# A change to a kernel

A Trainium2 kernel in raw Bass. Each change is traced through the code before it is run; then its result is given, and at the end why.

## The inputs

From the reference program:

~~~python
D_MODEL = 1024
BATCH = 1
SEQ = 512
DEPTH = 2
N_HEADS = 8
Q_LORA = 256
KV_LORA = 128
QK_NOPE = 64
QK_ROPE = 32
QK_DIM = QK_NOPE + QK_ROPE
V_DIM = 64
ATTN_WIDTH = N_HEADS * V_DIM
ROPE_THETA = 10000.0
Q_BLOCK = 128
D_SSM = 512
GROUP_CH = 16
N_GROUPS = D_SSM // GROUP_CH
STATE = 64
DT_MIN = 0.001
DT_MAX = 0.1
D_FF = ((8 * D_MODEL + 3 * 256 - 1) // (3 * 256)) * 256
IN_COLS = Q_LORA + KV_LORA + QK_ROPE + D_SSM + 2 * D_MODEL
EPS = 1e-6
kernel_name = "mla_s5_gated_hybrid_encoder"
_drawn_inputs = setup_inputs
def setup_inputs(seed: int = 0) -> dict:
    key = jax.random.key(seed)
    ks = jax.random.split(key, 32)
    def nrm(k, shape, fan_in):
        return jax.random.normal(k, shape, jnp.float32) * (fan_in ** -0.5)
    def gain(k, shape):
        return 1.0 + 0.02 * jax.random.normal(k, shape, jnp.float32)
    L = DEPTH
    n_idx = jnp.arange(STATE, dtype=jnp.float32)
    lam_re = -0.5 + 0.01 * jax.random.normal(ks[15], (L, 2, N_GROUPS, STATE), jnp.float32)
    lam_im = math.pi * n_idx + 0.01 * jax.random.normal(ks[16], (L, 2, N_GROUPS, STATE), jnp.float32)
    log_dt = jax.random.uniform(ks[17], (L, 2, N_GROUPS), jnp.float32,
                                minval=math.log(DT_MIN), maxval=math.log(DT_MAX))
    return {
        "x": jax.random.normal(ks[0], (BATCH, SEQ, D_MODEL), jnp.float32),
        "norm1_g": gain(ks[1], (L, D_MODEL)),
        "w_in": nrm(ks[2], (L, D_MODEL, IN_COLS), D_MODEL),
        "q_lat_g": gain(ks[3], (L, Q_LORA)),
        "w_uq": nrm(ks[4], (L, Q_LORA, N_HEADS * QK_DIM), Q_LORA),
        "kv_lat_g": gain(ks[5], (L, KV_LORA)),
        "w_uk": nrm(ks[6], (L, KV_LORA, N_HEADS * QK_NOPE), KV_LORA),
        "w_uv": nrm(ks[7], (L, KV_LORA, N_HEADS * V_DIM), KV_LORA),
        "q_norm_g": gain(ks[8], (L, QK_DIM)),
        "k_norm_g": gain(ks[9], (L, QK_DIM)),
        "w_attn_up": nrm(ks[10], (L, ATTN_WIDTH, D_MODEL), ATTN_WIDTH),
        "ssm_lam_re": lam_re,
        "ssm_lam_im": lam_im,
        "ssm_log_dt": log_dt,
        "ssm_b_re": nrm(ks[11], (L, 2, N_GROUPS, STATE, GROUP_CH), 2 * GROUP_CH),
        "ssm_b_im": nrm(ks[12], (L, 2, N_GROUPS, STATE, GROUP_CH), 2 * GROUP_CH),
        "ssm_c_re": nrm(ks[13], (L, 2, N_GROUPS, GROUP_CH, STATE), 2 * STATE),
        "ssm_c_im": nrm(ks[14], (L, 2, N_GROUPS, GROUP_CH, STATE), 2 * STATE),
        "ssm_d": jax.random.normal(ks[18], (L, D_SSM), jnp.float32),
        "w_glu": nrm(ks[19], (L, D_SSM, 2 * D_MODEL), D_SSM),
        "w_o": nrm(ks[20], (L, D_MODEL, D_MODEL), D_MODEL),
        "norm2_g": gain(ks[21], (L, D_MODEL)),
        "w_ffn_gate": nrm(ks[22], (L, D_MODEL, D_FF), D_MODEL),
        "w_ffn_up": nrm(ks[23], (L, D_MODEL, D_FF), D_MODEL),
        "w_ffn_down": nrm(ks[24], (L, D_FF, D_MODEL), D_FF),
    }
def setup_inputs(seed=0):
    import zlib
    import numpy as np
    out = dict(_drawn_inputs(seed))
    spreads = {}
    factors = {'norm1_g': 7.756,
     'q_lat_g': 8.0,
     'kv_lat_g': 8.0,
     'q_norm_g': 8.0,
     'k_norm_g': 8.0,
     'ssm_lam_re': 8.0,
     'ssm_b_re': 3.269,
     'ssm_b_im': 3.287,
     'ssm_c_re': 3.261,
     'ssm_c_im': 3.247,
     'norm2_g': 2.679}
    for name, (base, spread) in spreads.items():
        noise = np.random.default_rng([zlib.crc32(name.encode()), seed]).standard_normal(out[name].shape)
        drawn = base * np.exp(spread * noise) if base else spread * noise
        out[name] = jnp.asarray(drawn.astype(out[name].dtype))
    for name, factor in factors.items():
        out[name] = (out[name] * factor).astype(out[name].dtype)
    return out
~~~

## The kernel

This version passes the check below. Parts that the changes do not touch are left out, as marked.

~~~python
from contextlib import ExitStack
import numpy as np
import concourse.bass as bass
from concourse import mybir
ALU = mybir.AluOpType
ACT = mybir.ActivationFunctionType
AX = mybir.AxisListType
F32 = mybir.dt.float32
F32R = mybir.dt.float32r
P = 128
D_MODEL, SEQ, DEPTH = 1024, 512, 2
HEADS, QK, NOPE, ROPE, VD = 8, 96, 64, 32, 64
Q_LORA, KV_LORA = 256, 128
D_SSM, GCH, STATE = 512, 16, 64
D_FF = ((8 * D_MODEL + 3 * 256 - 1) // (3 * 256)) * 256
EPS = 1e-6
THETA = 10000.0
KT = D_MODEL // P
TT = SEQ // P
QC, LC = Q_LORA // P, (Q_LORA + KV_LORA) // P
LAT = Q_LORA + KV_LORA + ROPE
HALF = ROPE // 2
PAIRS = HEADS // 2
UNITS = 2 * TT
FB = D_FF // P
CHUNK = P // GCH
NCH = SEQ // CHUNK
BLOCKS = D_SSM // P
BG = P // GCH
PG = BG // 2
C8 = PG * 2
NPW = CHUNK + 1
KW = (2 * CHUNK - 1) * GCH
HC = D_MODEL // 2
S_U, S_LAT, S_GATE, S_ATT, S_UP, S_GLU, S_WO, S_FFN, S_DOWN = 0, 4, 8, 24, 28, 32, 40, 48, 92
SLABS = 116
RING = 4
STAGES = 2
AHEAD = 3
DOWN_SLABS = 12
C32 = BLOCKS * C8
PAR = 3 * C32 + 2 * C32 * GCH
DEEP = 3
QKV = 2 * (QK + NOPE + VD)
QKC = 2 * (QK + NOPE)
GCOLS = 2 * KT + LC
SM_SCALE = 1.0 / float(np.sqrt(QK))
MAGIC = 12582912.0
TWO_PI = 2 * np.pi
PI_A, PI_B = 6.28125, 0.00193500518798828125
PI_C = TWO_PI - PI_A - PI_B
PI_IN = 3.1415925
def build(nc, xT, stream, gcols, gqk, grows, dskip, params, cmat, rope, ident_in, out):
    with ExitStack() as ctx:
        def sem(name):
            return ctx.enter_context(nc.semaphore(name))
        def sb(name, shape, dt=F32):
            return ctx.enter_context(nc.sbuf_tensor(name, shape, dt))
        X = sb("X", [P, KT, SEQ])
# ... lines 60 to 64 left out
        eps = sb("eps", [P, 1])
        gcol = sb("gcol", [P, GCOLS])
        gcol2 = sb("gcol2", [QK, 2])
        grow = sb("grow", [P, 2, ROPE])
        ctab = sb("ctab", [P, 4, TT, HALF])
        dsk = sb("dsk", [GCH, DEPTH * BLOCKS * BG])
        csb = sb("csb", [P, 2, TT, HALF])
        SS = sb("SS", [P, SEQ])
        RS = sb("RS", [P, SEQ])
        rscol = sb("rscol", [P, TT])
        lst = sb("lst", [P, 2, TT])
        kss = sb("kss", [P, TT])
# ... lines 77 to 81 left out
        KD = sb("KD", [GCH, BG * GCH])
        KR = sb("KR", [P, TT, ROPE])
        krt = sb("krt", [P, 4, TT, HALF])
        gates_at = (nc.sbuf_base + 31) // 32 * 32
        gates = sb("gates", [P, 2 * KT, SEQ])
        arena_at = (nc.sbuf_base + 31) // 32 * 32
        ARENA = 109 * 1024
        ctx.enter_context(nc.sbuf_tensor("arena", [P, ARENA // 4 + 8], F32))
        class Region:
            def __init__(self, at):
                self.at = at
            def take(self, name, shape, dt=F32):
                size = int(np.prod(shape[1:])) * 4
                size = (size + 31) // 32 * 32
                assert self.at + size <= ARENA, (name, self.at, size)
                t = nc.alloc_sbuf_tensor_at(name, shape, dt, offset=arena_at + self.at)
                self.at += size
                return t
        XGB = KT * SEQ * 4 * 2
# ... lines 101 to 110 left out
        xg2h = nc.alloc_sbuf_tensor_at("xg2h", [P, KT, SEQ], F32R, offset=gates_at)
        xg2l = nc.alloc_sbuf_tensor_at("xg2l", [P, KT, SEQ], F32R, offset=gates_at + KT * SEQ * 4)
        r = Region(XGB)
        LZ = r.take("LZ", [P, TT, LAT])
        U = r.take("U", [P, BG, NCH])
        Call = r.take("Call", [P, BLOCKS, 2, C8 * GCH])
        rot = r.take("rot", [P, 3, C32])
        pwc = r.take("pwc", [P, 2, C32, NPW])
        pwi = r.take("pwi", [P, 2, C32, CHUNK])
        BB = r.take("BB", [P, 2, C32, GCH])
        BBb = r.take("BBb", [P, 2, C8, GCH])
        tmpp = r.take("tmpp", [P, 2, C8 // 2, P])
        BPI = r.take("BPI", [P, 2, C8, P])
        work_at = r.at
        work = r.take("work", [P, 2, C8 * NPW * GCH])
        in_at = r.at
        InT = r.take("InT", [P, 2, C8, P])
        CP = r.take("CP", [P, 2, C8, NPW * GCH])
        TR = r.take("TR", [P, 2, C8, NCH])
        decay = r.take("decay", [P, C8, NCH])
        S = r.take("S", [P, 2, C8, NCH])
        Toep = r.take("Toep", [P, BG, P])
        Kf = Region(work_at).take("Kf", [GCH, BG, KW])
        r2 = Region(in_at)
        RV = r2.take("RV", [P, 2, C8 * NCH])
        RT = r2.take("RT", [P, 2, C8 * NCH])
        Yb = Region(in_at).take("Yb", [NCH, CHUNK, P])
        Yt = SS
        r2 = Region(in_at)
# ... lines 140 to 143 left out
        r2 = Region(r.at - BG * P * 4 - C8 * NCH * 8 - C8 * NCH * 12)
        lsq = r2.take("lsq", [P, TT, LAT])
        ssm_end = r.at
# ... lines 147 to 151 left out
        QW = r.take("QW", [P, TT, 2, QK])
        KW_ = r.take("KW_", [P, TT, 2, QK])
# ... lines 154 to 177 left out
        u_scr = nc.dram_tensor("u_scr", [BLOCKS, CHUNK, P, NCH], F32).ap()
        y_scr = nc.dram_tensor("y_scr", [BLOCKS, P, SEQ], F32).ap()
        ps = ctx.enter_context(nc.psum_tensor("ps", [P, 8, SEQ], F32))
# ... lines 181 to 201 left out
        lat_rms = sem("lat_rms")
        latn_ready = sem("latn_ready")
# ... lines 204 to 209 left out
        pow_ready = sem("pow_ready")
# ... lines 211 to 213 left out
        bpi_ready = sem("bpi_ready")
        cp_ready = sem("cp_ready")
        inT_ps = sem("inT_ps")
# ... lines 217 to 220 left out
        toep_loaded = sem("toep_loaded")
        v_ps = sem("v_ps")
        s_ready = sem("s_ready")
        y_done = sem("y_done")
# ... lines 225 to 265 left out
        pool_entered = sem("pool_entered")
        entered = sem("entered")
        stored = sem("stored")
        TURN = ((0, 0), (2, 1), (1, 6), (3, 7))
# ... lines 270 to 285 left out
        def _(pool):
            pool.memset(ones[:], 1.0)
            pool.memset(eps[:], EPS)
            pool.drain().then_inc(const_set, 1)
            def remainder(n, s):
                pool.wait_ge(wh_ready, n + 1)
                pool.wait_ge(slab_done, n + 1)
                pool.tensor_tensor(wl[:, s, :], stage[:, s % STAGES, :], wh[:, s, :].bitcast(F32),
                                   ALU.subtract).then_inc(wl_ready, 1)
            with pool.Fori(0, DEPTH) as l:
                for n in range(S_GATE):
                    remainder(SLABS * l + n, n % RING)
                with pool.Fori(0, BLOCKS) as b:
                    for half in range(2):
                        if half == 0:
                            pool.wait_ge(pow_ready, l + 1)
                            pool.wait_ge(inT_ps, BLOCKS * l + b + 1)
                            pool.sem_inc(pool_entered, 1)
                        c0 = C8 // 2 * half
                        sh = [P, C8 // 2, CHUNK, GCH]
                        cols = bass.ds(C8 * b + c0, C8 // 2)
                        o = [BPI[:, r, c0:c0 + C8 // 2, :].rearrange("p c (s g) -> p c s g", g=GCH) for r in range(2)]
                        w = [pwi[:, r, cols, :][:, :, :, None].broadcast_to(sh) for r in range(2)]
                        a = [BB[:, r, cols, :][:, :, None, :].broadcast_to(sh) for r in range(2)]
                        t = [tmpp[:, r].rearrange("p c (s g) -> p c s g", g=GCH) for r in range(2)]
                        pool.tensor_tensor(o[0], a[0], w[0], ALU.mult)
                        pool.tensor_tensor(o[1], a[0], w[1], ALU.mult)
                        pool.tensor_tensor(t[0], a[1], w[1], ALU.mult)
                        pool.tensor_tensor(t[1], a[1], w[0], ALU.mult)
                        pool.drain()
                        pool.tensor_tensor(o[0], o[0], t[0], ALU.subtract)
                        pool.tensor_tensor(o[1], o[1], t[1], ALU.add).then_inc(bpi_ready, 1)
                        pool.drain()
                        for j in range(2):
                            remainder(SLABS * l + S_GATE + 4 * b + (2 * half + j), 2 * half + j)
                for j in range(PAIRS):
                    remainder(SLABS * l + S_ATT + j, j)
                def normed(n):
                    pool.wait_ge(qk_inv, n + 1)
                    pool.sem_inc(pool_entered, 1)
                    r2 = [ast[:, c, :].rearrange("p (t h) -> p t h", h=2) for c in range(2)]
                    pool.tensor_tensor(QW[:], qkv[:, :, 0:2 * QK].rearrange("p t (h q) -> p t h q", h=2),
                       r2[0][:, :, :, None].broadcast_to([P, TT, 2, QK]), ALU.mult)
                    pool.tensor_tensor(KW_[:, :, :, 0:NOPE], qkv[:, :, 2 * QK:QKC].rearrange("p t (h q) -> p t h q", h=2),
                       r2[1][:, :, :, None].broadcast_to([P, TT, 2, NOPE]), ALU.mult)
                    pool.tensor_tensor(KW_[:, :, :, NOPE:QK], KR[:, :, None, :].broadcast_to([P, TT, 2, ROPE]),
                       r2[1][:, :, :, None].broadcast_to([P, TT, 2, ROPE]), ALU.mult)
                    pool.drain()
                def rotated():
                    q1, q2 = QW[:, :, :, NOPE:NOPE + HALF], QW[:, :, :, NOPE + HALF:QK]
                    cs = [ctab[:, c, :, None, :].broadcast_to([P, TT, 2, HALF]) for c in range(4)]
                    for o, a, w in ((0, q1, cs[0]), (1, q2, cs[1]), (2, q2, cs[2]), (3, q1, cs[3])):
                        pool.tensor_tensor(rt[:, o], a, w, ALU.mult)
                    pool.drain()
                    pool.tensor_tensor(q1, rt[:, 0], rt[:, 1], ALU.subtract)
                    pool.tensor_tensor(q2, rt[:, 2], rt[:, 3], ALU.add)
                    pool.drain().then_inc(qk_ready, 1)
                def v_rest(n):
                    pool.wait_ge(vh_ready, n + 1)
                    pool.tensor_tensor(vl[:], qkv[:, :, QKC:QKV], vh[:].bitcast(F32), ALU.subtract).then_inc(v_ready, 1)
                normed(PAIRS * l)
                rotated()
# ... lines 348 to 356 left out
        def _(act):
            def copy(o, i, **kw):
                return act.activation(o, i, ACT.Copy, **kw)
            def split(l, n, j):
                act.wait_ge(staged[j % STAGES], 16 * (SLABS // STAGES * l + 1) + 8 * (n - j % STAGES))
                act.wait_ge(slab_done, SLABS * l + n + 1)
                copy(wh[:, j, :], stage[:, j % STAGES, :]).then_inc(wh_ready, 1)
# ... lines 364 to 368 left out
            with act.Fori(0, DEPTH) as l:
                act.wait_ge(slab_done, RING + SLABS * l)
                act.dma_start(gcol[:], gcols[l]).then_inc(gain_loaded, 16)
                act.dma_start(gcol2[:], gqk[l]).then_inc(gain_loaded, 16)
                act.dma_start(grow[:].rearrange("p a q -> p (a q)"), grows[l]).then_inc(gain_loaded, 16)
                act.dma_start(par[:], params[l]).then_inc(par_loaded, 16)
                act.dma_start(Call[:].rearrange("p b r c -> p (b r c)"), cmat[l]).then_inc(par_loaded, 16)
                for j in range(AHEAD):
                    split(l, j, j)
                act.wait_ge(gain_loaded, 48 * l + 48)
                for k in range(KT):
# ... lines 380 to 382 left out
                    copy(xgh[:, k, :], X[:, k, :], scale=gcol[:, k:k + 1])
                    act.activation(sq[:, k % 2, :], X[:, k, :], ACT.Square).then_inc(xh_ready, 1)
                act.wait_ge(par_loaded, 32 * l + 32)
                act.activation(small[:, 0, :], par[:, 2 * C32:3 * C32], ACT.Exp).then_inc(dt_ready, 1)
# ... lines 387 to 391 left out
                act.activation(small[:, 11, :], small[:, 5, :], ACT.Sin)
                act.activation(rot[:, 2, :], small[:, 6, :], ACT.Sin).then_inc(trig_ready, 1)
                split(l, S_U + AHEAD, AHEAD)
                act.wait_ge(const_loaded, 48)
                act.wait_ge(const_set, 1)
                act.wait_ge(stat_ready, 2 * l + 1)
                act.activation(RS[:], ps[:, 4, :], ACT.Sqrt, bias=eps[:], scale=1.0 / D_MODEL).then_inc(rms_ready, 1)
                for j in range(4):
                    if j:
# ... lines 401 to 405 left out
                split(l, S_LAT + AHEAD + 3, (AHEAD + 3) % RING)
                act.wait_ge(slab_done, RING + SLABS * l + S_LAT + 4)
                act.wait_ge(rcol_ready, l + 1)
                for t in range(TT):
                    copy(LZ[:, t, :], ps[:, 4 + t, 0:LAT], scale=rscol[:, t:t + 1]).then_inc(lat_copied, 1)
                act.drain()
                for t in range(TT):
                    act.activation(lsq[:, t, 0:Q_LORA], LZ[:, t, 0:Q_LORA], ACT.Square, accum_out=lst[:, 0, t:t + 1])
                    act.activation(lsq[:, t, Q_LORA:LC * P], LZ[:, t, Q_LORA:LC * P], ACT.Square,
                                   accum_out=lst[:, 1, t:t + 1])
                    act.activation(lsq[:, t, LC * P:LAT], LZ[:, t, LC * P:LAT], ACT.Square,
                                   accum_out=kss[:, t:t + 1])
                act.drain()
                act.activation(lst[:, 0, :], lst[:, 0, :], ACT.Sqrt, bias=eps[:], scale=1.0 / Q_LORA)
                act.activation(lst[:, 1, :], lst[:, 1, :], ACT.Sqrt, bias=eps[:], scale=1.0 / KV_LORA).then_inc(lat_rms, 1)
                act.wait_ge(u_sent, 64 * l + 64)
                with act.Fori(0, BLOCKS) as b:
                    act.dma_start(U[:].rearrange("p g k -> p (g k)"),
                                  u_scr[b].rearrange("s (c g) k -> (s c) (g k)", g=BG)).then_inc(u_loaded, 16)
                    act.wait_ge(inT_ps, BLOCKS * l + b + 2)
                    for c in range(2):
                        for h in range(2):
# ... lines 428 to 430 left out
                    for j in range(4):
                        split(l, S_GATE + AHEAD + 4 * b + j, (AHEAD + j) % RING)
                        if j == 1:
# ... lines 434 to 440 left out
                            for s in range(CHUNK):
                                at = (CHUNK - 1 - s) * GCH
                                act.dma_start(Toep[s * GCH:(s + 1) * GCH, :, :], Kf[:, :, at:at + P])\
                                   .then_inc(toep_loaded, 16)
                        if j == 3:
                            act.wait_ge(y_done, BLOCKS * l + b + 2)
                            for gi in range(2):
                                last = copy(Yb[:].rearrange("k s (g c) -> k g s c", c=GCH)[:, gi::2, :, :],
                                            ps[0:NCH, 2 + gi, :].rearrange("k (g s c) -> k g s c", s=CHUNK, c=GCH))
                            last.then_inc(y_copied, 1)
                        act.wait_ge(gate_free, 2 * KT * l + 4 * b + (j + 3))
# ... lines 452 to 457 left out
                split(l, S_ATT + AHEAD, AHEAD)
# ... lines 459 to 462 left out
                def raw(n, t):
                    act.wait_ge(qkv_ps, TT * n + t + 1)
                    copy(qkv[:, t, :], ps[:, 6 + t % 2, 0:QKV]).then_inc(qkv_copied, 1)
                def squares(n):
                    act.wait_ge(qkv_copied, TT * n + TT)
                    act.activation(qks[:], qkv[:, :, 0:QKC], ACT.Square).then_inc(qk_sq, 1)
                def root(n):
                    act.wait_ge(qk_ss, n + 1)
                    act.activation(ast[:], ast[:], ACT.Sqrt, bias=eps[:], scale=1.0 / QK).then_inc(qk_rms, 1)
                def turned(n):
                    for i, (c, bank) in enumerate(TURN):
                        act.wait_ge(qkT_ps, 4 * n + i + 1)
                        copy(qkTh[:, c, :], ps[0:QK, bank, :], scale=gcol2[:, c // 2:c // 2 + 1]).then_inc(qkTh_ready, 1)
                def units(hp, last):
                    n = PAIRS * l + hp
                    for u in range(UNITS + 2):
                        at = UNITS * n + u
                        if u < UNITS:
# ... lines 481 to 484 left out
                            act.activation(prob[:, e, :], ps[:, bank, :], ACT.Exp, bias=nmx[:, e:e + 1],
                                           scale=SM_SCALE, accum_out=psm[:, e:e + 1]).then_inc(exp_ready, 1)
                        if not last and 1 <= u <= TT:
                            if u == 1:
# ... lines 489 to 563 left out
        def _(dve):
            tt, ts, stt, cp = dve.tensor_tensor, dve.tensor_scalar, dve.scalar_tensor_tensor, dve.tensor_copy
            MUL, ADD, SUB = ALU.mult, ALU.add, ALU.subtract
            def complex_product(o, a, b, t):
                tt(o[0], a[0], b[0], MUL)
                tt(o[1], a[0], b[1], MUL)
                tt(t[0], a[1], b[1], MUL)
                tt(t[1], a[1], b[0], MUL)
                dve.drain()
                tt(o[0], o[0], t[0], SUB)
                return tt(o[1], o[1], t[1], ADD)
# ... lines 575 to 578 left out
            with dve.Fori(0, DEPTH) as l:
                for k in range(KT):
                    dve.wait_ge(xh_ready, KT * l + k + 1)
                    stt(xgl[:, k, :], X[:, k, :], gcol[:, k:k + 1], xgh[:, k, :].bitcast(F32), MUL, SUB)
                    if k == 0:
                        cp(SS[:], sq[:, 0, :]).then_inc(xg_ready, 1)
                    else:
                        tt(SS[:], SS[:], sq[:, k % 2, :], ADD).then_inc(xg_ready, 1)
                    dve.drain()
                f = lambda i, n=1: small[:, i, :] if n == 1 else small[:, i:i + n, :]
# ... lines 589 to 608 left out
                dve.drain()
                ts(f(5, 2), f(5, 2), TWO_PI / 4, None, ADD).then_inc(ang_ready, 1)
                dve.wait_ge(rms_ready, 2 * l + 1)
                dve.reciprocal(RS[:], RS[:]).then_inc(rs_ready, 1)
                dve.drain()
                for j in range(4):
                    dve.wait_ge(slab_done, RING + SLABS * l + S_U + j + 1)
                    if j:
                        dve.wait_ge(u_sent, 64 * l + 16 * j)
                    tt(uT[:].rearrange("p s k -> p k s"), ps[:, j, :].rearrange("p (k s) -> p k s", s=CHUNK),
                       RS[:].rearrange("p (k s) -> p k s", s=CHUNK), MUL).then_inc(u_taken, 1)
                    if j == 1:
                        dve.wait_ge(rcol_ps, l + 1)
                        cp(rscol[:], ps[:, 5, 0::P]).then_inc(rcol_ready, 1)
                        dve.wait_ge(trig_ready, l + 1)
                        tt(f(17), f(7), f(11), MUL)
# ... lines 625 to 660 left out
                        dve.drain().then_inc(pow_ready, 1)
                dve.wait_ge(lat_rms, l + 1)
                dve.reciprocal(lst[:], lst[:])
                kr = LZ[:, :, LC * P:LAT]
                tt(kr, kr, grow[:, 1:2, :].broadcast_to([P, TT, ROPE]), MUL)
                dve.drain()
                for t in range(TT):
                    ts(LZ[:, t, 0:Q_LORA], LZ[:, t, 0:Q_LORA], lst[:, 0, t:t + 1], None, MUL)
                    ts(LZ[:, t, Q_LORA:LC * P], LZ[:, t, Q_LORA:LC * P], lst[:, 1, t:t + 1], None, MUL)
                k1_, k2_ = LZ[:, :, LC * P:LC * P + HALF], LZ[:, :, LC * P + HALF:LAT]
                cos, sin = csb[:, 0, :, :], csb[:, 1, :, :]
                for o, a, b in ((0, k1_, cos), (1, k2_, sin), (2, k2_, cos), (3, k1_, sin)):
                    tt(krt[:, o, :, :], a, b, MUL)
                dve.drain()
                tt(KR[:, :, 0:HALF], krt[:, 0, :, :], krt[:, 1, :, :], SUB)
                tt(KR[:, :, HALF:ROPE], krt[:, 2, :, :], krt[:, 3, :, :], ADD)
                for o, trig, g in ((0, cos, 0), (1, sin, 1), (2, cos, 1), (3, sin, 0)):
                    tt(ctab[:, o, :, :], trig, grow[:, 0:1, g * HALF:(g + 1) * HALF].broadcast_to([P, TT, HALF]), MUL)
                dve.drain().then_inc(latn_ready, 1)
                def gate(b, j):
                    dve.wait_ge(slab_done, RING + SLABS * l + S_GATE + 4 * b + (j + 1))
                    tt(gates[:, 4 * b + j, :], ps[:, j % 2, :], RS[:], MUL).then_inc(gate_free, 1)
                def turns(b, tmp):
                    cols = bass.ds(C8 * b, C8)
                    cp(TR[:, 0, :, 0], rot[:, 2, cols])
                    cp(TR[:, 1, :, 0], rot[:, 1, cols])
                    cp(decay[:], rot[:, 0, cols][:, :, None].broadcast_to([P, C8, NCH]))
                    dve.drain()
                    dve.memset(decay[:, :, 0], 0.0)
                    m = 1
                    while m < NCH:
                        w = [TR[:, r, :, m - 1:m].broadcast_to([P, C8, m]) for r in range(2)]
                        a = [TR[:, r, :, 0:m] for r in range(2)]
                        o = [TR[:, r, :, m:2 * m] for r in range(2)]
                        t = [tmp[:, r, 0:C8 * m].rearrange("p (c m) -> p c m", m=m) for r in range(2)]
                        complex_product(o, a, w, t)
                        dve.drain()
                        m *= 2
                def matrices(b):
                    cols = bass.ds(C8 * b, C8)
                    dve.wait_ge(toep_loaded, 128 * (BLOCKS * l + b + 1))
                    sh = [P, C8, NPW, GCH]
                    o = [CP[:, r].rearrange("p c (s g) -> p c s g", g=GCH) for r in range(2)]
                    w = [pwc[:, r, cols, :][:, :, :, None].broadcast_to(sh) for r in range(2)]
                    a = [Call[:, bass.ds(b, 1), r, :].rearrange("p o (c g) -> p (o c) g", g=GCH)[:, :, None, :]
                         .broadcast_to(sh) for r in range(2)]
                    t = [work[:, r, :].rearrange("p (c s g) -> p c s g", s=NPW, g=GCH) for r in range(2)]
                    tt(t[0], a[1], w[1], MUL)
                    tt(t[1], a[1], w[0], MUL)
                    dve.wait_ge(y_done, BLOCKS * l + b + 1)
                    tt(o[0], a[0], w[0], MUL)
                    tt(o[1], a[0], w[1], MUL)
                    cp(BBb[:], BB[:, :, cols, :])
                    dve.drain()
                    c0, c1 = (CP[:, r].rearrange("p c q -> p (c q)") for r in range(2))
                    tt(c0, c0, work[:, 0, :], SUB)
                    stt(c1, c1, -1.0, work[:, 1, :], MUL, SUB).then_inc(cp_ready, 1)
                def s5(b, more):
                    gate(b, 0)
                    dve.drain()
                    dve.wait_ge(v_ps, BLOCKS * l + b + 1)
                    T0, T1 = (TR[:, r].rearrange("p c k -> p (c k)") for r in range(2))
                    tt(RV[:, 0, :], ps[:, 2, :], T0, MUL)
                    tt(RV[:, 1, :], ps[:, 3, :], T0, MUL)
                    tt(RT[:, 0, :], ps[:, 3, :], T1, MUL)
                    tt(RT[:, 1, :], ps[:, 2, :], T1, MUL)
                    dve.drain()
                    tt(RV[:, 0, :], RV[:, 0, :], RT[:, 0, :], ADD)
                    tt(RV[:, 1, :], RV[:, 1, :], RT[:, 1, :], SUB)
                    dve.drain()
                    dec = decay[:].rearrange("p c k -> p (c k)")
                    for r in range(2):
                        dve.tensor_tensor_scan(RT[:, r, :], dec, RV[:, r, :], 0.0, MUL, ADD)
                    dve.memset(S[:, :, 0::2, 0], 0.0)
                    dve.memset(S[:, :, 1::2, NCH - 1], 0.0)
                    dve.drain()
                    tt(RV[:, 0, :], RT[:, 0, :], T0, MUL)
                    tt(RV[:, 1, :], RT[:, 1, :], T0, MUL)
                    dve.drain()
                    tt(RT[:, 0, :], RT[:, 0, :], T1, MUL)
                    tt(RT[:, 1, :], RT[:, 1, :], T1, MUL)
                    dve.drain()
                    for r, op in ((0, SUB), (1, ADD)):
                        a, b_ = (w.rearrange("p (c k) -> p c k", k=NCH) for w in (RV[:, r, :], RT[:, 1 - r, :]))
                        tt(S[:, r, 0::2, 1:NCH], a[:, 0::2, 0:NCH - 1], b_[:, 0::2, 0:NCH - 1], op)
                        last = tt(S[:, r, 1::2, 0:NCH - 1], a[:, 1::2, NCH - 2::-1], b_[:, 1::2, NCH - 2::-1], op)
                    last.then_inc(s_ready, 1)
                    dve.wait_ge(k_copied, BLOCKS * l + b + 1)
                    mid = (CHUNK - 1) * GCH
                    kd = KD[:].rearrange("p (g c) -> p g c", c=GCH)
                    tt(kd, ident[0:GCH, None, 0:GCH].broadcast_to([GCH, BG, GCH]),
                       dsk[:, bass.ds(BG * (BLOCKS * l + b), BG)][:, :, None].broadcast_to([GCH, BG, GCH]), MUL)
                    for gi in range(2):
                        kv = ps[0:GCH, 4 + 2 * gi:6 + 2 * gi, :].rearrange("p b (h c) -> p (b h) c", h=2)
                        tt(Kf[:, gi::2, mid:P], Kf[:, gi::2, mid:P], kv[:, :, 0:GCH], ADD)
                    dve.drain()
                    tt(Kf[:, :, mid:P], Kf[:, :, mid:P], kd, ADD).then_inc(k_ready, 1)
                    if more:
                        turns(b + 1, RT)
                    gate(b, 1)
                    gate(b, 2)
                    if more:
                        matrices(b + 1)
                    gate(b, 3)
                    dve.drain()
                turns(0, work)
                matrices(0)
                with dve.Fori(0, BLOCKS - 1) as b:
# ... lines 769 to 775 left out
                def sums(n):
                    dve.wait_ge(qk_sq, n + 1)
                    dve.tensor_reduce(ast[:, 0, :], qks[:, :, 0:2 * QK].rearrange("p t (h q) -> p t h q", h=2),
                                      AX.X, ADD)
                    dve.tensor_reduce(ast[:, 1, :], qks[:, :, 2 * QK:QKC].rearrange("p t (h q) -> p t h q", h=2),
                                      AX.X, ADD)
                    dve.drain()
                    k2 = ast[:, 1, :].rearrange("p (t h) -> p t h", h=2)
                    tt(k2, k2, kss[:, :, None].broadcast_to([P, TT, 2]), ADD).then_inc(qk_ss, 1)
                def inverse(n):
                    dve.wait_ge(qk_rms, n + 1)
                    dve.reciprocal(ast[:], ast[:]).then_inc(qk_inv, 1)
                def turned(n):
                    for i, (c, bank) in enumerate(TURN):
                        dve.wait_ge(qkTh_ready, 4 * n + (i + 1))
                        stt(qkTl[:, c, :], ps[0:QK, bank, :], gcol2[:, c // 2:c // 2 + 1],
                            qkTh[:, c, :].bitcast(F32), MUL, SUB).then_inc(qkT_ready, 1)
                def output(hp):
                    dve.wait_ge(oh_ready, PAIRS * l + hp + 1)
                    tt(oTl[0:VD, hp, :], ps[0:VD, 4, :], oTh[0:VD, hp, :].bitcast(F32), SUB)
                    tt(oTl[VD:P, hp, :], ps[VD:P, 5, :], oTh[VD:P, hp, :].bitcast(F32), SUB).then_inc(o_ready, 1)
                def units(hp, first=False, last=False):
                    n = PAIRS * l + hp
                    for u in range(UNITS + 2):
                        at = UNITS * n + u
                        if u < UNITS:
# ... lines 802 to 804 left out
                            dve.drain()
                            ts(nmx[:, e:e + 1], mxs[:, e:e + 1], -SM_SCALE, None, MUL).then_inc(max_ready, 1)
                        if 1 <= u <= UNITS:
                            e = (u - 1) % DEEP
# ... lines 809 to 895 left out
            def products(o, wt, x, start, stop):
                pe.matmul(o, wt[0], x[0], start=start, stop=False)
                pe.matmul(o, wt[0], x[1], start=False, stop=False)
                return pe.matmul(o, wt[1], x[0], start=False, stop=stop)
            def weight(s, a, n):
                return wh[:, s, a:a + n], wl[:, s, a:a + n]
            def enter():
                pe.sem_inc(entered, 1)
# ... lines 904 to 909 left out
                def ready(n):
                    pe.wait_ge(wl_ready, SLABS * l + n + 1)
# ... lines 912 to 941 left out
                    def gate(j):
                        ready(S_GATE + 4 * b + j)
                        pe.wait_ge(gate_free, 2 * KT * l + 4 * b + (j + 1))
                        for k in range(KT):
                            last = products(ps[:, j % 2, :], weight(j, k * P, P), (xgh[:, k, :], xgl[:, k, :]),
                                            k == 0, k == KT - 1)
                        last.then_inc(slab_done, 1)
# ... lines 949 to 1028 left out
                def turn(n):
                    pe.wait_ge(qk_ready, n + 1)
                    pe.sem_inc(slab_done, 1)
                    for c, bank in TURN:
                        for t in range(TT):
                            last = pe.transpose(ps[0:QK, bank, t * P:(t + 1) * P], (QW, KW_)[c // 2][:, t, c % 2, :],
                                                ident[:])
                        last.then_inc(qkT_ps, 1)
# ... lines 1037 to 1136 left out
def lay_out(x, norm1_g, w_in, q_lat_g, w_uq, kv_lat_g, w_uk, w_uv, q_norm_g, k_norm_g,
            w_attn_up, ssm_lam_re, ssm_lam_im, ssm_log_dt, ssm_b_re, ssm_b_im, ssm_c_re,
            ssm_c_im, ssm_d, w_glu, w_o, norm2_g, w_ffn_gate, w_ffn_up, w_ffn_down):
    L = DEPTH
    def cols(w, n):
        _, k, m = w.shape
        return w.reshape(L, k // P, P, m // n, n).transpose(0, 3, 2, 1, 4)
    stream = np.zeros((L, SLABS, P, 1024), np.float32)
    def put(at, n, parts, col=0):
        parts = parts.reshape(L, n, P, -1)
        stream[:, at:at + n, :, col:col + parts.shape[-1]] = parts
# ... lines 1148 to 1161 left out
        at = S_DOWN + DOWN_SLABS * h
# ... lines 1163 to 1165 left out
    def column(g):
        return g.reshape(L, -1, P).transpose(0, 2, 1)
# ... lines 1168 to 1172 left out
    def state(a):
        a = a.reshape((L, 2, BLOCKS, PG, 2, STATE, -1))
        return a.transpose(0, 4, 5, 2, 3, 1, 6).reshape(L, P, BLOCKS, -1)
# ... lines 1176 to 1187 left out
def kernel(**inputs):
# ... lines 1189 to 1193 left out
    for name, a in data.items():
        a = np.ascontiguousarray(a)
        arrays[f"in_{name}"] = a
        args.append(nc.dram_tensor(f"in_{name}", a.shape, mybir.dt.from_np(a.dtype), kind="ExternalInput").ap())
    args.append(nc.dram_tensor("out_x", (KT, P, SEQ), F32, kind="ExternalOutput").ap())
# ... lines 1199 to 1202 left out
~~~

## The check

Each version is built for the chip and then run in the instruction-level simulator with its race detector on. The run must end, and the outputs must be finite and agree with the reference within bounds. A version can fail by a data race, a semaphore race, a deadlock, NaN or inf, wrong values, a read of memory that it has not written, or a refusal by the build. The simulator fills memory that was never written with NaN and refuses most reads of bytes that still belong to an earlier tile.

## Change 1, to the kernel above

~~~diff
--- before.py
+++ after.py
@@ -108,6 +108,7 @@
         hidh = r.take("hidh", [P, FB, SEQ], F32R)
         hidl = r.take("hidl", [P, FB, SEQ], F32R)
         ffn_end = r.at
+        lsq = nc.alloc_sbuf_tensor_at("lsq", [P, TT, LAT], F32, offset=gates_at + (2 * KT - TT) * SEQ * 4)
         xg2h = nc.alloc_sbuf_tensor_at("xg2h", [P, KT, SEQ], F32R, offset=gates_at)
         xg2l = nc.alloc_sbuf_tensor_at("xg2l", [P, KT, SEQ], F32R, offset=gates_at + KT * SEQ * 4)
         r = Region(XGB)
@@ -141,9 +142,6 @@
         small = r2.take("small", [P, 26, C32])
         pwr = r2.take("pwr", [P, 2, C32, NPW])
         uT = Region(r.at - BG * P * 4).take("uT", [P, CHUNK, NCH])
-        r2 = Region(r.at - BG * P * 4 - C8 * NCH * 8 - C8 * NCH * 12)
-        lsq = r2.take("lsq", [P, TT, LAT])
-        ssm_end = r.at
         r = Region(XGB)
         qks = r.take("qks", [P, TT, 5 * VD])
         rt = r.take("rt", [P, 4, TT, 2, HALF])
@@ -207,7 +205,6 @@
         gate_free = sem("gate_free")
         gate_done = sem("gate_done")
         par_loaded = sem("par_loaded")
-        pow_ready = sem("pow_ready")
         dt_ready = sem("dt_ready")
         ang_ready = sem("ang_ready")
         trig_ready = sem("trig_ready")
@@ -295,29 +292,33 @@
             with pool.Fori(0, DEPTH) as l:
                 for n in range(S_GATE):
                     remainder(SLABS * l + n, n % RING)
-                with pool.Fori(0, BLOCKS) as b:
-                    for half in range(2):
-                        if half == 0:
-                            pool.wait_ge(pow_ready, l + 1)
-                            pool.wait_ge(inT_ps, BLOCKS * l + b + 1)
-                            pool.sem_inc(pool_entered, 1)
-                        c0 = C8 // 2 * half
-                        sh = [P, C8 // 2, CHUNK, GCH]
-                        cols = bass.ds(C8 * b + c0, C8 // 2)
-                        o = [BPI[:, r, c0:c0 + C8 // 2, :].rearrange("p c (s g) -> p c s g", g=GCH) for r in range(2)]
-                        w = [pwi[:, r, cols, :][:, :, :, None].broadcast_to(sh) for r in range(2)]
-                        a = [BB[:, r, cols, :][:, :, None, :].broadcast_to(sh) for r in range(2)]
-                        t = [tmpp[:, r].rearrange("p c (s g) -> p c s g", g=GCH) for r in range(2)]
-                        pool.tensor_tensor(o[0], a[0], w[0], ALU.mult)
-                        pool.tensor_tensor(o[1], a[0], w[1], ALU.mult)
-                        pool.tensor_tensor(t[0], a[1], w[1], ALU.mult)
-                        pool.tensor_tensor(t[1], a[1], w[0], ALU.mult)
-                        pool.drain()
-                        pool.tensor_tensor(o[0], o[0], t[0], ALU.subtract)
-                        pool.tensor_tensor(o[1], o[1], t[1], ALU.add).then_inc(bpi_ready, 1)
-                        pool.drain()
-                        for j in range(2):
-                            remainder(SLABS * l + S_GATE + 4 * b + (2 * half + j), 2 * half + j)
+                def s5(b, more):
+                    for j in range(4):
+                        remainder(SLABS * l + S_GATE + 4 * b + j, j)
+                        if more and j in (1, 2):
+                            half = j - 1
+                            if half == 0:
+                                pool.wait_ge(inT_ps, BLOCKS * l + b + 2)
+                                pool.sem_inc(pool_entered, 1)
+                            c0 = C8 // 2 * half
+                            sh = [P, C8 // 2, CHUNK, GCH]
+                            cols = bass.ds(C8 * (b + 1) + c0, C8 // 2)
+                            o = [BPI[:, r, c0:c0 + C8 // 2, :].rearrange("p c (s g) -> p c s g", g=GCH)
+                                 for r in range(2)]
+                            w = [pwi[:, r, cols, :][:, :, :, None].broadcast_to(sh) for r in range(2)]
+                            a = [BB[:, r, cols, :][:, :, None, :].broadcast_to(sh) for r in range(2)]
+                            t = [tmpp[:, r].rearrange("p c (s g) -> p c s g", g=GCH) for r in range(2)]
+                            pool.tensor_tensor(o[0], a[0], w[0], ALU.mult)
+                            pool.tensor_tensor(o[1], a[0], w[1], ALU.mult)
+                            pool.tensor_tensor(t[0], a[1], w[1], ALU.mult)
+                            pool.tensor_tensor(t[1], a[1], w[0], ALU.mult)
+                            pool.drain()
+                            pool.tensor_tensor(o[0], o[0], t[0], ALU.subtract)
+                            pool.tensor_tensor(o[1], o[1], t[1], ALU.add).then_inc(bpi_ready, 1)
+                            pool.drain()
+                with pool.Fori(0, BLOCKS - 1) as b:
+                    s5(b, True)
+                s5(BLOCKS - 1, False)
                 for j in range(PAIRS):
                     remainder(SLABS * l + S_ATT + j, j)
                 def normed(n):
@@ -408,18 +409,19 @@
                 act.wait_ge(rcol_ready, l + 1)
                 for t in range(TT):
                     copy(LZ[:, t, :], ps[:, 4 + t, 0:LAT], scale=rscol[:, t:t + 1]).then_inc(lat_copied, 1)
-                act.drain()
-                for t in range(TT):
-                    act.activation(lsq[:, t, 0:Q_LORA], LZ[:, t, 0:Q_LORA], ACT.Square, accum_out=lst[:, 0, t:t + 1])
-                    act.activation(lsq[:, t, Q_LORA:LC * P], LZ[:, t, Q_LORA:LC * P], ACT.Square,
-                                   accum_out=lst[:, 1, t:t + 1])
-                    act.activation(lsq[:, t, LC * P:LAT], LZ[:, t, LC * P:LAT], ACT.Square,
-                                   accum_out=kss[:, t:t + 1])
-                act.drain()
-                act.activation(lst[:, 0, :], lst[:, 0, :], ACT.Sqrt, bias=eps[:], scale=1.0 / Q_LORA)
-                act.activation(lst[:, 1, :], lst[:, 1, :], ACT.Sqrt, bias=eps[:], scale=1.0 / KV_LORA).then_inc(lat_rms, 1)
+                def squares_of_latents():
+                    act.drain()
+                    for t in range(TT):
+                        act.activation(lsq[:, t, 0:Q_LORA], LZ[:, t, 0:Q_LORA], ACT.Square, accum_out=lst[:, 0, t:t + 1])
+                        act.activation(lsq[:, t, Q_LORA:LC * P], LZ[:, t, Q_LORA:LC * P], ACT.Square,
+                                       accum_out=lst[:, 1, t:t + 1])
+                        act.activation(lsq[:, t, LC * P:LAT], LZ[:, t, LC * P:LAT], ACT.Square,
+                                       accum_out=kss[:, t:t + 1])
+                    act.drain()
+                    act.activation(lst[:, 0, :], lst[:, 0, :], ACT.Sqrt, bias=eps[:], scale=1.0 / Q_LORA)
+                    act.activation(lst[:, 1, :], lst[:, 1, :], ACT.Sqrt, bias=eps[:], scale=1.0 / KV_LORA).then_inc(lat_rms, 1)
                 act.wait_ge(u_sent, 64 * l + 64)
-                with act.Fori(0, BLOCKS) as b:
+                def s5(b, first=False):
                     act.dma_start(U[:].rearrange("p g k -> p (g k)"),
                                   u_scr[b].rearrange("s (c g) k -> (s c) (g k)", g=BG)).then_inc(u_loaded, 16)
                     act.wait_ge(inT_ps, BLOCKS * l + b + 2)
@@ -448,6 +450,8 @@
                                 last = copy(Yb[:].rearrange("k s (g c) -> k g s c", c=GCH)[:, gi::2, :, :],
                                             ps[0:NCH, 2 + gi, :].rearrange("k (g s c) -> k g s c", s=CHUNK, c=GCH))
                             last.then_inc(y_copied, 1)
+                        if j == 3 and first:
+                            squares_of_latents()
                         act.wait_ge(gate_free, 2 * KT * l + 4 * b + (j + 3))
                         act.activation(gates[:, 4 * b + j, :], gates[:, 4 * b + j, :], ACT.Sigmoid).then_inc(gate_done, 1)
                     act.wait_ge(yt_ps, BLOCKS * l + b + 1)
@@ -455,6 +459,9 @@
                     copy(Yt[:], ps[:, 2, :]).then_inc(yt_copied, 1)
                     act.wait_ge(yt_copied, BLOCKS * l + b + 2)
                     act.dma_start(y_scr[b], Yt[:]).then_inc(y_sent, 16)
+                s5(0, True)
+                with act.Fori(1, BLOCKS) as b:
+                    s5(b)
                 split(l, S_ATT + AHEAD, AHEAD)
                 act.wait_ge(latT_ps, l + 1)
                 for c in range(LC):
@@ -611,6 +618,41 @@
                 dve.wait_ge(rms_ready, 2 * l + 1)
                 dve.reciprocal(RS[:], RS[:]).then_inc(rs_ready, 1)
                 dve.drain()
+                def turns(b, tmp):
+                    cols = bass.ds(C8 * b, C8)
+                    cp(TR[:, 0, :, 0], rot[:, 2, cols])
+                    cp(TR[:, 1, :, 0], rot[:, 1, cols])
+                    cp(decay[:], rot[:, 0, cols][:, :, None].broadcast_to([P, C8, NCH]))
+                    dve.drain()
+                    dve.memset(decay[:, :, 0], 0.0)
+                    m = 1
+                    while m < NCH:
+                        w = [TR[:, r, :, m - 1:m].broadcast_to([P, C8, m]) for r in range(2)]
+                        a = [TR[:, r, :, 0:m] for r in range(2)]
+                        o = [TR[:, r, :, m:2 * m] for r in range(2)]
+                        t = [tmp[:, r, 0:C8 * m].rearrange("p (c m) -> p c m", m=m) for r in range(2)]
+                        complex_product(o, a, w, t)
+                        dve.drain()
+                        m *= 2
+                def matrices(b):
+                    cols = bass.ds(C8 * b, C8)
+                    dve.wait_ge(toep_loaded, 128 * (BLOCKS * l + b + 1))
+                    sh = [P, C8, NPW, GCH]
+                    o = [CP[:, r].rearrange("p c (s g) -> p c s g", g=GCH) for r in range(2)]
+                    w = [pwc[:, r, cols, :][:, :, :, None].broadcast_to(sh) for r in range(2)]
+                    a = [Call[:, bass.ds(b, 1), r, :].rearrange("p o (c g) -> p (o c) g", g=GCH)[:, :, None, :]
+                         .broadcast_to(sh) for r in range(2)]
+                    t = [work[:, r, :].rearrange("p (c s g) -> p c s g", s=NPW, g=GCH) for r in range(2)]
+                    tt(t[0], a[1], w[1], MUL)
+                    tt(t[1], a[1], w[0], MUL)
+                    dve.wait_ge(y_done, BLOCKS * l + b + 1)
+                    tt(o[0], a[0], w[0], MUL)
+                    tt(o[1], a[0], w[1], MUL)
+                    cp(BBb[:], BB[:, :, cols, :])
+                    dve.drain()
+                    c0, c1 = (CP[:, r].rearrange("p c q -> p (c q)") for r in range(2))
+                    tt(c0, c0, work[:, 0, :], SUB)
+                    stt(c1, c1, -1.0, work[:, 1, :], MUL, SUB).then_inc(cp_ready, 1)
                 for j in range(4):
                     dve.wait_ge(slab_done, RING + SLABS * l + S_U + j + 1)
                     if j:
@@ -658,64 +700,39 @@
                             cp(pwi[:, r, 1::2, :], pwr[:, r, 1::2, 0:CHUNK])
                             cp(pwc[:, r, 0::2, :], pwr[:, r, 0::2, :])
                             last = cp(pwc[:, r, 1::2, :], pwr[:, r, 1::2, ::-1])
-                        dve.drain().then_inc(pow_ready, 1)
-                dve.wait_ge(lat_rms, l + 1)
-                dve.reciprocal(lst[:], lst[:])
-                kr = LZ[:, :, LC * P:LAT]
-                tt(kr, kr, grow[:, 1:2, :].broadcast_to([P, TT, ROPE]), MUL)
-                dve.drain()
-                for t in range(TT):
-                    ts(LZ[:, t, 0:Q_LORA], LZ[:, t, 0:Q_LORA], lst[:, 0, t:t + 1], None, MUL)
-                    ts(LZ[:, t, Q_LORA:LC * P], LZ[:, t, Q_LORA:LC * P], lst[:, 1, t:t + 1], None, MUL)
-                k1_, k2_ = LZ[:, :, LC * P:LC * P + HALF], LZ[:, :, LC * P + HALF:LAT]
-                cos, sin = csb[:, 0, :, :], csb[:, 1, :, :]
-                for o, a, b in ((0, k1_, cos), (1, k2_, sin), (2, k2_, cos), (3, k1_, sin)):
-                    tt(krt[:, o, :, :], a, b, MUL)
-                dve.drain()
-                tt(KR[:, :, 0:HALF], krt[:, 0, :, :], krt[:, 1, :, :], SUB)
-                tt(KR[:, :, HALF:ROPE], krt[:, 2, :, :], krt[:, 3, :, :], ADD)
-                for o, trig, g in ((0, cos, 0), (1, sin, 1), (2, cos, 1), (3, sin, 0)):
-                    tt(ctab[:, o, :, :], trig, grow[:, 0:1, g * HALF:(g + 1) * HALF].broadcast_to([P, TT, HALF]), MUL)
-                dve.drain().then_inc(latn_ready, 1)
+                        dve.drain()
+                        sh = [P, C8, CHUNK, GCH]
+                        dve.wait_ge(inT_ps, BLOCKS * l + 1)
+                        complex_product([BPI[:, r].rearrange("p c (s g) -> p c s g", g=GCH) for r in range(2)],
+                                        [BB[:, r, 0:C8, None, :].broadcast_to(sh) for r in range(2)],
+                                        [pwi[:, r, 0:C8, :, None].broadcast_to(sh) for r in range(2)],
+                                        [work[:, r, 0:C8 * P].rearrange("p (c s g) -> p c s g", s=CHUNK, g=GCH)
+                                         for r in range(2)]).then_inc(bpi_ready, 2)
+                turns(0, work)
+                matrices(0)
                 def gate(b, j):
                     dve.wait_ge(slab_done, RING + SLABS * l + S_GATE + 4 * b + (j + 1))
                     tt(gates[:, 4 * b + j, :], ps[:, j % 2, :], RS[:], MUL).then_inc(gate_free, 1)
-                def turns(b, tmp):
-                    cols = bass.ds(C8 * b, C8)
-                    cp(TR[:, 0, :, 0], rot[:, 2, cols])
-                    cp(TR[:, 1, :, 0], rot[:, 1, cols])
-                    cp(decay[:], rot[:, 0, cols][:, :, None].broadcast_to([P, C8, NCH]))
-                    dve.drain()
-                    dve.memset(decay[:, :, 0], 0.0)
-                    m = 1
-                    while m < NCH:
-                        w = [TR[:, r, :, m - 1:m].broadcast_to([P, C8, m]) for r in range(2)]
-                        a = [TR[:, r, :, 0:m] for r in range(2)]
-                        o = [TR[:, r, :, m:2 * m] for r in range(2)]
-                        t = [tmp[:, r, 0:C8 * m].rearrange("p (c m) -> p c m", m=m) for r in range(2)]
-                        complex_product(o, a, w, t)
-                        dve.drain()
-                        m *= 2
-                def matrices(b):
-                    cols = bass.ds(C8 * b, C8)
-                    dve.wait_ge(toep_loaded, 128 * (BLOCKS * l + b + 1))
-                    sh = [P, C8, NPW, GCH]
-                    o = [CP[:, r].rearrange("p c (s g) -> p c s g", g=GCH) for r in range(2)]
-                    w = [pwc[:, r, cols, :][:, :, :, None].broadcast_to(sh) for r in range(2)]
-                    a = [Call[:, bass.ds(b, 1), r, :].rearrange("p o (c g) -> p (o c) g", g=GCH)[:, :, None, :]
-                         .broadcast_to(sh) for r in range(2)]
-                    t = [work[:, r, :].rearrange("p (c s g) -> p c s g", s=NPW, g=GCH) for r in range(2)]
-                    tt(t[0], a[1], w[1], MUL)
-                    tt(t[1], a[1], w[0], MUL)
-                    dve.wait_ge(y_done, BLOCKS * l + b + 1)
-                    tt(o[0], a[0], w[0], MUL)
-                    tt(o[1], a[0], w[1], MUL)
-                    cp(BBb[:], BB[:, :, cols, :])
-                    dve.drain()
-                    c0, c1 = (CP[:, r].rearrange("p c q -> p (c q)") for r in range(2))
-                    tt(c0, c0, work[:, 0, :], SUB)
-                    stt(c1, c1, -1.0, work[:, 1, :], MUL, SUB).then_inc(cp_ready, 1)
-                def s5(b, more):
+                def latents():
+                    dve.wait_ge(lat_rms, l + 1)
+                    dve.reciprocal(lst[:], lst[:])
+                    kr = LZ[:, :, LC * P:LAT]
+                    tt(kr, kr, grow[:, 1:2, :].broadcast_to([P, TT, ROPE]), MUL)
+                    dve.drain()
+                    for t in range(TT):
+                        ts(LZ[:, t, 0:Q_LORA], LZ[:, t, 0:Q_LORA], lst[:, 0, t:t + 1], None, MUL)
+                        ts(LZ[:, t, Q_LORA:LC * P], LZ[:, t, Q_LORA:LC * P], lst[:, 1, t:t + 1], None, MUL)
+                    k1_, k2_ = LZ[:, :, LC * P:LC * P + HALF], LZ[:, :, LC * P + HALF:LAT]
+                    cos, sin = csb[:, 0, :, :], csb[:, 1, :, :]
+                    for o, a, b in ((0, k1_, cos), (1, k2_, sin), (2, k2_, cos), (3, k1_, sin)):
+                        tt(krt[:, o, :, :], a, b, MUL)
+                    dve.drain()
+                    tt(KR[:, :, 0:HALF], krt[:, 0, :, :], krt[:, 1, :, :], SUB)
+                    tt(KR[:, :, HALF:ROPE], krt[:, 2, :, :], krt[:, 3, :, :], ADD)
+                    for o, trig, g in ((0, cos, 0), (1, sin, 1), (2, cos, 1), (3, sin, 0)):
+                        tt(ctab[:, o, :, :], trig, grow[:, 0:1, g * HALF:(g + 1) * HALF].broadcast_to([P, TT, HALF]), MUL)
+                    dve.drain().then_inc(latn_ready, 1)
+                def s5(b, more, first=False):
                     gate(b, 0)
                     dve.drain()
                     dve.wait_ge(v_ps, BLOCKS * l + b + 1)
@@ -761,11 +778,12 @@
                     gate(b, 2)
                     if more:
                         matrices(b + 1)
+                    if first:
+                        latents()
                     gate(b, 3)
                     dve.drain()
-                turns(0, work)
-                matrices(0)
-                with dve.Fori(0, BLOCKS - 1) as b:
+                s5(0, True, first=True)
+                with dve.Fori(1, BLOCKS - 1) as b:
                     s5(b, True)
                 s5(BLOCKS - 1, False)
                 dve.wait_ge(latTh_ready, l + 1)
~~~

### Trace

**Step 1, hunks in order.**
1. New `lsq` at `gates_at + (2 * KT - TT) * SEQ * 4`.
2. Old `lsq` and the name `ssm_end` go.
3. Semaphore `pow_ready` goes.
4. Pool: the block loop becomes `s5(b, more)`. BPI of block b+1 is built after remainders 1 and 2 of block b; block 0 is no longer built here.
5. ACT: squares of latents become a function, called in block 0 at `j == 3`; block 0 is peeled.
6. DVE: `turns` and `matrices` are defined earlier. BPI of block 0 is built on DVE with `work` as temporary, `then_inc(bpi_ready, 2)`. `turns(0, work)` and `matrices(0)` precede the latents, which move into `s5(0)` before `gate(b, 3)`; block 0 is peeled.

**Step 2, new `lsq` bytes.** Offset is 12*2048 = 24576, size 4*416*4 = 6656, end 31232, below 32768. It covers gates 12 to 15. Does anything live there in block 0? Block 0 uses gates 0 to 3. `xg2l` covers gates 8 to 15, but belongs to the FFN of the layer before; ACT starts a layer with `act.wait_ge(slab_done, RING + SLABS * l)`. The first later gate writer is `gate(3, 0)` on DVE, after `latents()` has passed `dve.wait_ge(lat_rms, l + 1)`. That increment follows `act.drain()` behind all squares. The reuse is ordered both ways.

**Step 3, removed names.** `ssm_end` has no printed reader; lines 101 to 110 and 154 to 177 are left out, so a reader there cannot be excluded. `pow_ready` has one printed waiter, in Pool, and it goes in the same diff.

**Step 4, BPI of block 0 on DVE.** Sizes: C8 = 8, CHUNK = 8, GCH = 16, C32 = 32. `work[:, r, 0:C8 * P]` takes 1024 of 1152 elements, viewed as [8, 8, 16]. BPI is viewed the same way. `BB[:, r, 0:C8, None, :]` gives [P, 8, 1, 16] and `pwi[:, r, 0:C8, :, None]` gives [P, 8, 8, 1]; both broadcast to `sh`. All inputs start at partition 0, in SBUF. The rank equals that of `matrices`. The arithmetic is a0w0 - a1w1 and a0w1 + a1w0, as Pool had it. `dve.drain()` stands between the `pwi` copies and the product, and another inside `complex_product`.

**Step 5, who else uses `work`?** `Kf` sits at `work_at`. The Toep DMAs of the previous layer read Kf, and DVE now writes `work` before `matrices(0)` waits on `toep_loaded`. Can the DMA still be reading? ACT waits for y_done before copying the last block's Yb, and the PE's Y product consumes the loaded Toep; its exact wait is in left-out lines. DVE enters block work of layer 1 only after many later `slab_done` values, which come from the PE after that product. In the layer itself ACT writes Kf after the K products, which need `cp_ready` from `matrices(0)`. `turns(0, work)` first issues copies and a drain before its temporary is written, so the product's reads of `work` have ended.

**Step 6, BPI reuse and `bpi_ready`.** DVE waits `inT_ps >= 4l + 1`: 1 at l = 0, 5 at l = 1. ACT takes block b's transposes at 4l + b + 2, so the count starts at 1, and 5 means the PE has finished block 3's transposes of layer 0. That orders DVE after Pool's last BPI and the PE's last read. Pool for b = 0 waits 4l + 2, after the PE's block 0 transposes; for b = 2, 4l + 4. The total per layer is 2 + 3*2 = 8, as before. Can Pool's increments meet the block 0 wait? They come only after `inT_ps` of block 0, which follows that wait. Two engines raise the semaphore, in one fixed order.

**Step 7, an increment of 2.** The Trainium skill (overview page) states that compute semaphores increment by 1. Is 2 refused? The page gives it beside DMA's 16 as a constraint and describes no failure. The passing code starts `toep_loaded` at 128 before any Toep load by some left-out means. This stays an unresolved build risk, not a shown fault.

**Step 8, Pool without `pow_ready`.** Pool reads `pwi` and `BB` for blocks 1 to 3. DVE writes them, drains, builds BPI 0, increments `bpi_ready`; the PE transposes and increments `inT_ps`; Pool waits. The chain closes through the PE. `pool_entered` falls from four to three increments in the blocks; no printed wait reads it, and other waits would lie in left-out lines.

**Step 9, Pool order and deadlock.** Block 0: remainders 8 and 9, wait inT_ps, BPI half, remainder 10, half, remainder 11. ACT split slab 10 earlier, through `S_LAT + AHEAD + 3`. Slab 11's stage slot needs remainder 9, which precedes the Pool wait. Slab 12 needs remainder 10, after it; ACT itself waits for the same `inT_ps` before splitting 11. The PE would have to run gate 2 before its transposes for a cycle; its block order is left out. Middle block 1 is the same with four added. Block 3 has only remainders.

**Step 10, latents inside block 0.** ACT at `j == 3` waits `y_done >= 4l + 2`, copies Yb, then squares LZ. DVE reaches `latents()` after `matrices(1)`, which already waits for `y_done >= 4l + 2`. So the new DVE wait depends on ACT passing a point whose condition holds. ACT's split of slab 14 needs slab_done 15, that is slab 10, gate 2, which needs gate 0 taken by DVE. ACT's later `gate_free` wait for gate 3 comes after the squares, and DVE issues gate 3 after `lat_rms`. No cycle.

**Step 11, users of the latents.** Does the PE want `latn_ready` before the blocks? That line is left out. ACT reads the transposes in PSUM after all blocks, at `act.wait_ge(latT_ps, l + 1)`, and the blocks use banks 0 to 7, so those transposes must follow the blocks. LZ has its own bytes until then; `kss`, `lst`, `krt`, `KR` and `ctab` are separate tensors, and `kss`, `KR` and `ctab` are read in attention.

**Step 12, early `turns(0)` and `matrices(0)`.** They no longer stand behind `lat_rms`. CP overlaps the tail of `pwr` in the early scratch. DVE's last reads of it precede BPI 0 and drains; ACT's Sin writes precede `trig_ready`, which DVE has waited for. `Call` arrives under `par_loaded`, which ACT waits for before `trig_ready`. ACT writes InT over that scratch only after `inT_ps >= 4l + 2`, behind `bpi_ready`. uT lies in Toep, untouched by either function.

**Step 13, loop bounds.** ACT runs 0, then 1 to 3. DVE runs 0, then 1 and 2, then 3 with `more` false. Pool runs 0 to 2, then 3. Integer block indices work in `bass.ds`, `u_scr[0]` and the wait sums. `latents` has its own local `b`.

**Step 14, weighing.** No printed line gives a fault. The riskiest new access is DVE's write of BPI 0, closed by `dve.wait_ge(inT_ps, BLOCKS * l + 1)`. Remaining doubts are the increment of 2, a hidden use of `ssm_end` and the unseen PE order. The forecast is a pass.

Verdict before the run: it passes the check (chance of passing: 83 in 100).

### Result

The version passed the check.

## Why change 1 passed

A near version deadlocked:

~~~text
DeadlockException: Deadlock detected!
simulate(): machine quiescent with 6 timeline(s) still parked — deadlock:
  Core 0: ACT waits for SP, SP waits for PL, PL waits for PE, PE waits for ACT.
  The program has branches, so an instruction said to be still to come may never run.
  Core 0: ACT is stuck at I-641 (RegisterAlu, just before kernel.py:360): staged0 (Sem103) is 80 and must be >= 96. SP I-136 (DMACopy, kernel.py:277) adds 16 on each pass of its loop, and SP is stuck in that loop at I-5473.
[cut]
~~~

From that version to this one:

~~~diff
--- before.py
+++ after.py
@@ -294,6 +294,8 @@
                     remainder(SLABS * l + n, n % RING)
                 def s5(b, more):
-                    for half in range(2):
-                        if more:
+                    for j in range(4):
+                        remainder(SLABS * l + S_GATE + 4 * b + j, j)
+                        if more and j in (1, 2):
+                            half = j - 1
                             if half == 0:
                                 pool.wait_ge(inT_ps, BLOCKS * l + b + 2)
@@ -315,6 +317,4 @@
                             pool.tensor_tensor(o[1], o[1], t[1], ALU.add).then_inc(bpi_ready, 1)
                             pool.drain()
-                        for j in range(2):
-                            remainder(SLABS * l + S_GATE + 4 * b + (2 * half + j), 2 * half + j)
                 with pool.Fori(0, BLOCKS - 1) as b:
                     s5(b, True)
~~~

The place most easily broken was Pool's order in its new `s5`. There `remainder(SLABS * l + S_GATE + 4 * b + j, j)` runs for j = 0 and 1 before `pool.wait_ge(inT_ps, BLOCKS * l + b + 2)`.

In the near version that wait stood before any remainder of the block. Its message reports `staged0` at 80, with 96 required. By `16 * (SLABS // STAGES * l + 1) + 8 * (n - j % STAGES)` in layer 0, 96 belongs to slab 10; 80 is five loads, of slabs 0, 2, 4, 6 and 8. ACT asks for slab 10 in `split(l, S_LAT + AHEAD + 3, (AHEAD + 3) % RING)`, ahead of the `LZ` copies and the blocks. `stage` has two slots, so slab 10 takes the slot of slab 8, which Pool's remainder 8 must read first. Pool stood at `inT_ps`, which PE raises, and PE waited for ACT. The message names that ring of four; PE's wait is left out, likely for the `LZ` copies.

With remainder 8 first, the slot is freed, slab 10 loads and ACT goes on. Slab 11's slot is freed by remainder 9, also before the wait.

The deciding rule, from the code and the message: an in-order queue must not wait on a result whose makers still need that queue's later work.

On a chip. No chip run of this version is shown, and a pass in the simulator leaves that open.

The trace in hindsight. The forecast was right. Step 9 decided it, by placing remainders 8 and 9 ahead of Pool's `inT_ps` wait. It showed the freed slot only for slab 11, and of slab 10 said that ACT had split it earlier; the near version's hang was that very split, lacking remainder 8. Steps 5, 9, 11 and 12 rest partly on left-out PE, ACT or scratch lines. The pass settles, for the build and the simulator, the increment of 2, the removed `ssm_end` and the unseen PE order.

To carry over. When a wait is moved within an engine that also frees staging slots, find which slot each upstream engine needs before it can produce the awaited increment, and check that the freeing instruction stands before the wait.
